# A change to a kernel

A Trainium2 kernel in raw Bass. Each change is traced through the code before it is run; then its result is given, and at the end why.

## The inputs

From the reference program:

~~~python
D_MODEL = 1024
BATCH = 1
SEQ = 512
DEPTH = 2
GRID_W = 64
CTX_LEN = 256
N_MIXERS = 2
CHUNK_A = 128
D_A = 2 * D_MODEL
GROUPS_A = 8
RET_HEADS = 4
RET_DK = D_MODEL // RET_HEADS
RET_DV = 2 * RET_DK
RET_CHUNK = 128
QK_W = RET_HEADS * RET_DK
V_W = RET_HEADS * RET_DV
B_IN_W = 2 * QK_W + 3 * V_W
ROPE_BASE = 10000.0
D_FF = 4 * D_MODEL
LN_EPS = 1e-5
DN_ALPHA = (2 * DEPTH) ** 0.25
DN_BETA = (8 * DEPTH) ** -0.25
N_A_LAYERS = (DEPTH + 1) // 2
N_B_LAYERS = DEPTH // 2
kernel_name = 'hybrid_gmlp_retention_deepnorm_dit'
_drawn_inputs = setup_inputs
def setup_inputs(seed: int = 0) -> dict:
    key = jax.random.key(seed)
    ks = jax.random.split(key, 26)
    f32 = jnp.float32
    def nrm(k, shape, scale=1.0):
        return jax.random.normal(k, shape, f32) * scale
    h_idx = jnp.arange(RET_HEADS, dtype=f32)
    decay_base = -(5.0 + h_idx) * jnp.log(2.0)
    return {
        'x': nrm(ks[0], (BATCH, SEQ, D_MODEL)),
        'c': nrm(ks[1], (BATCH, D_MODEL)),
        'ctx': nrm(ks[2], (BATCH, CTX_LEN, D_MODEL)),
        'c_ctx': nrm(ks[3], (D_MODEL,)),
        'ada_w': nrm(ks[4], (DEPTH, D_MODEL, 6 * D_MODEL), D_MODEL ** -0.5),
        'ada_b': nrm(ks[5], (DEPTH, 6 * D_MODEL), 0.02),
        'ln1_g': 1.0 + nrm(ks[6], (DEPTH, D_MODEL), 0.02),
        'ln1_b': nrm(ks[7], (DEPTH, D_MODEL), 0.02),
        'ln2_g': 1.0 + nrm(ks[8], (DEPTH, D_MODEL), 0.02),
        'ln2_b': nrm(ks[9], (DEPTH, D_MODEL), 0.02),
        'ffn_w1': nrm(ks[10], (DEPTH, D_MODEL, D_FF), D_MODEL ** -0.5),
        'ffn_w2': nrm(ks[11], (DEPTH, D_FF, D_MODEL), D_FF ** -0.5 * DN_BETA),
        'a_w_in': nrm(ks[12], (N_A_LAYERS, D_MODEL, 2 * D_A), D_MODEL ** -0.5),
        'a_b_in': nrm(ks[13], (N_A_LAYERS, 2 * D_A), 0.02),
        'a_ln_g': 1.0 + nrm(ks[14], (N_A_LAYERS, D_A), 0.02),
        'a_ln_b': nrm(ks[15], (N_A_LAYERS, D_A), 0.02),
        'a_w_s': nrm(ks[16], (N_A_LAYERS, GROUPS_A, CHUNK_A, CHUNK_A), CHUNK_A ** -0.5),
        'a_b_s': 1.0 + nrm(ks[17], (N_A_LAYERS, GROUPS_A, CHUNK_A), 0.02),
        'a_w_out': nrm(ks[18], (N_A_LAYERS, D_A, D_MODEL), D_A ** -0.5 * DN_BETA),
        'b_w_in': nrm(ks[19], (N_B_LAYERS, D_MODEL, B_IN_W), D_MODEL ** -0.5),
        'b_decay': jnp.broadcast_to(decay_base, (N_B_LAYERS, 2, RET_HEADS)) + nrm(ks[20], (N_B_LAYERS, 2, RET_HEADS), 0.05),
        'b_w_out': nrm(ks[21], (N_B_LAYERS, V_W, D_MODEL), V_W ** -0.5 * DN_BETA),
    }
def setup_inputs(seed=0):
    import zlib
    import numpy as np
    out = dict(_drawn_inputs(seed))
    spreads = {}
    factors = {'a_b_in': 8.0, 'a_ln_g': 8.0, 'a_ln_b': 8.0, 'a_b_s': 8.0}
    for name, (base, spread) in spreads.items():
        noise = np.random.default_rng([zlib.crc32(name.encode()), seed]).standard_normal(out[name].shape)
        drawn = base * np.exp(spread * noise) if base else spread * noise
        out[name] = jnp.asarray(drawn.astype(out[name].dtype))
    for name, factor in factors.items():
        out[name] = (out[name] * factor).astype(out[name].dtype)
    return out
~~~

## The kernel

This version passes the check below. Parts that the changes do not touch are left out, as marked.

~~~python
import math
from contextlib import ExitStack
import concourse.bass as bass
from concourse import mybir
F32 = mybir.dt.float32
F32R = mybir.dt.float32r
ACT = mybir.ActivationFunctionType
ALU = mybir.AluOpType
P = 128
D = 1024
KC = D // P
LAT, CTX = 4, 2
TILES0 = LAT + CTX
TOK0 = TILES0 * P
TOKL = LAT * P
HALF0 = TOK0 // 2
DEPTH = 2
# ... lines 18 to 20 left out
CH = 4
PIECES_A = 2048 // 512
PIECES_F = 4096 // 512
UNIT = 1024
RAW, SPL = 4, 2
SLOTS_M0, SLOTS_M1 = 8, 4
WIDE_M0, WIDE_M1 = 1024, 6 * D // (4096 // 512)
PIECES_MIXED = -(-2 * D // WIDE_M1)
# ... lines 29 to 34 left out
def _blocks(order, unit, half1, swept, phase=None):
# ... lines 36 to 49 left out
def _mod(group, units, rows=None):
# ... lines 51 to 71 left out
_V0 = _mod(0, range(8), 6) + [("cols0", 7, "D")]
_V0 += _mod(1, range(4)) + [("unit0", None, None)] + _mod(1, range(4, 8), 6) + [("cols1", 7, "D")]
_V0 += [("unit1", None, None), ("unit2", None, None)] + _mod(2, range(4)) + [(f"v{t}", t, "D") for t in range(3)]
_V0 += _mod(2, range(4, 8), 6) + [(f"v{t}", t, "D") for t in range(3, 6)] + [("cols2", 7, "D")]
_V = [("unit0", None, None)] + _mod(0, range(2)) + [("unit1", None, None)] + _mod(0, range(2, 4))
_V += [("unit2", None, None)] + _mod(0, range(4, 8), 6) + [(f"v{t}", t, "D") for t in range(6)] + [("cols0", 7, "D")]
_GMLP = []
# ... lines 79 to 85 stand in the diff
_HEAD = [("q0", 4, "D"), ("q1", 5, "D"), ("k0", 6, "D"), ("kc0", 2, "D"), ("k1", 7, "D"), ("kc1", 3, "D")]
_HEAD += _tokens("v", TILES0, 4)
_HEAD += [(f"s{t}", [6, 7, 4, 5, 6, 7][t], "A") for t in range(TILES0)]
_HEAD += _tokens("gf", LAT, 8) + [(f"of{t}", 4 + t, "D") for t in range(LAT)]
_HEAD += _tokens("gb", LAT, 12) + [("ob3", 7, "D"), ("ob2", 6, "D"), ("ob1", 5, "D"), ("y3", 7, "D"), ("ob0", 4, "D")]
_HEAD += [(f"y{t}", 4 + t, "D") for t in (2, 1, 0)]
PHASES = [
    ("v0", 1, _V0, dict(units=4, stage=2 * KC, full=2 * KC, mods=3)),
    ("v", 3, _V, dict(units=4, mods=1)),
    ("rowsum", 1, [("rs0", 4, "A"), ("rs1", 5, "A")], {}),
    ("gmlp", PIECES_A - 1, _GMLP + _down(TILES0, 4), dict(units=8, stage=2 * CH, full=2 * CH, add=2 * TILES0)),
# ... lines 97 to 103 stand in the diff
    ("ln0b", 1, _ln("ln0b"), dict(stage=2 * KC)),
    ("heads", HEADS - 1, _HEAD + _down(LAT, 16), dict(units=20, stage=18, full=16, add=2 * LAT)),
    ("headz", 1, _HEAD + _blocks(LN_ORDER["ln1a"], 16, HALF1["headz"], 1, "ln1a"),
     dict(units=20, stage=18, full=16, add=2 * LAT)),
    ("ln1a", 1, _ln("ln1a"), dict(stage=2 * KC)),
    ("ffn1a", 1, _FFN1 + _down(LAT, 4), dict(units=8, stage=CH, full=CH, add=2 * LAT)),
# ... lines 110 to 121 left out
BASE = {}
_sum = dict.fromkeys(PER["v"], 0)
for _n in ORDER:
    BASE[_n] = dict(_sum)
# ... lines 126 to 130 left out
def before(kind, phase, i=0):
    return i * PER[phase][kind] + BASE[phase][kind]
def step_of(phase, i, label):
    return count("step", phase, i, [s[0] for s in STEPS[phase]].index(label))
def drained(phase, i, label):
    steps = STEPS[phase]
    at = [s[0] for s in steps].index(label)
    who = steps[at][2]
    mine = [s[0] for s in steps if s[2] == who]
    if phase in ("heads", "headz"):
        for order in (("kc0", "kc1", "k0", "k1"), ("y2", "ob0")):
            if label in order:
                first = min(mine.index(x) for x in order)
                return who, count(who, phase, i, first + order.index(label))
    return who, count(who, phase, i, mine.index(label))
# ... lines 146 to 151 left out
    at = [s[0] for s in steps].index(label)
    bank = steps[at][1]
# ... lines 154 to 169 left out
def build(nc, w_units, mod0_units, mod1_units, xT_d, x_d, ctx_d, cols_d, cvec_d, wsT_d, bs_d, bv_d, ln_d, decay_d, dist_d, rope_d,
          small_d, out_d):
    keep = ExitStack()
    with keep:
        def sem(name):
            return keep.enter_context(nc.semaphore(name))
        def sb(name, shape, dt=F32, scope=keep):
            return scope.enter_context(nc.sbuf_tensor(name, shape, dt))
# ... lines 178 to 184 left out
        stage = sb("stage", [P, 2, 512])
# ... lines 186 to 190 left out
        NCOL = cols_d.shape[1]
        cols = sb("cols", [P, NCOL])
        scT = sb("scT", [P, KC, 32])
        cvec = sb("cvec", [P, KC, 2])
        modc = sb("modc", [P, DEPTH, 48, 2])
# ... lines 196 to 199 left out
        col1 = sb("col1", [P, KC, 2])
# ... lines 201 to 208 left out
        ADAB, LNC, BU, LNG, LNB = 0, 96, 160, 176, 192
# ... lines 210 to 215 left out
        act_hi0 = sb("act_hi0", [P, CH, TOK0], F32R, layer0)
        act_lo0 = sb("act_lo0", [P, CH, TOK0], F32R, layer0)
# ... lines 218 to 230 left out
        mod1 = sb("mod1", [P, SLOTS_M1, WIDE_M1], scope=in_ffn0)
# ... lines 232 to 234 left out
        macc = sb("macc", [P, 2, WIDE_M1], scope=in_ffn0)
# ... lines 236 to 261 left out
        bank = [keep.enter_context(nc.psum_tensor(f"bank{b}", [P, 512], F32)) for b in range(8)]
        w_in = [sem(f"w_in{s}") for s in range(RAW)]
        mod0_in = [sem(f"mod0_in{s}") for s in range(SLOTS_M0)]
        mod1_in = [sem(f"mod1_in{s}") for s in range(SLOTS_M1)]
# ... lines 266 to 277 left out
        act_drain = sem("act_drain")
        dve_drain = sem("dve_drain")
# ... lines 280 to 284 left out
        col_ready = sem("col_ready")
# ... lines 286 to 314 left out
        mod_used = sem("mod_used")
        COLS = {"ln0a": (colS, colB), "ln0b": (colS, colB), "ln1a": (colS1, colB1)}
        rows_d = nc.dram_tensor("gate_rows_d", (4, 2, D), F32).ap()
        DRAIN = {"A": act_drain, "D": dve_drain}
# ... lines 319 to 348 left out
        XL_BASE = {"ln0a": 0, "ln0b": 2, "ln1a": 4}
        FWD_W = [512, 512, 512, 384, 256, 128]
        BWD_W = [512, 512, 512, 384, 256, 128]
        COL_READY = {"ln0a": 4, "ln0b": 8, "ln1a": 12}
        UNIT_END = {
            "v0": ["unit0", "unit1", "unit2", f"v{TILES0 - 1}"],
# ... lines 355 to 360 stand in the diff
                      f"down0.{LAT - 1}", "unit18", f"down1.{LAT - 1}"],
        }
        for p, z in (("gmlp", "gmlpz"), ("ffn0", "ffn0z"), ("heads", "headz"), ("ffn1", "ffn1z")):
            UNIT_END[z] = UNIT_END[p][:-3]
# ... lines 365 to 367 left out
        def _(sp):
# ... lines 369 to 377 left out
            def mods1(n, used=None, i=0):
                if used is not None:
                    sp.wait_ge(mod_used, used)
                s = n % SLOTS_M1
                sp.dma_start(mod1[:, s, :], mod1_units[i * KC + n]).then_inc(mod1_in[s], 16)
            def store_gate(r, layer, part, groups):
                for v in range(groups):
                    sp.dma_start(rows_d[r, v, :].rearrange("(j p) -> p j", p=P),
                                 modc[:, layer, 8 * part:8 * part + 8, v], allow_slow_non_contiguous=True)                        .then_inc(rows_out, 16)
# ... lines 387 to 423 left out
            sp.wait_ge(dve_drain, drained("v0", 0, "cols2")[1])
# ... lines 425 to 433 left out
            sp.wait_ge(pe_step, step_of("v", 2, "rows0"))
# ... lines 435 to 437 left out
            sp.wait_ge(dve_drain, drained("v", 2, "cols0")[1])
            store_gate(1, 0, 5, 2)
            sp.wait_ge(rows_out, 32)
            load_gate(0, 2)
# ... lines 442 to 448 stand in the diff
            load_lnbc(lnbc0, 0)
            for n in range(SLOTS_M1):
                mods1(n)
                weights(at + n)
            at += RAW
# ... lines 454 to 471 stand in the diff
            sp.wait_ge(rows_out, 96)
            sp.wait_ge(dve_drain, drained("ffn0z", 0, f"down1.{LAT - 1}")[1])
            load_gate(2, 1)
            def weights_from(first, n):
                with nc.sync.Fori(0, n // RAW) as i:
# ... lines 477 to 486 left out
            sp.wait_ge(dve_drain, drained("headz", 0, "down1.0")[1])
# ... lines 488 to 490 left out
            sp.wait_ge(res_base, BASE_RES["ln1a"] + LAT)
# ... lines 492 to 501 left out
        def _(pe):
# ... lines 503 to 525 left out
            def token_units(phase, i, k0, name, tiles, ready=None, between=()):
                between = dict(between)
                for q in range(4):
# ... lines 529 to 531 left out
                    for t in range(tiles):
                        if q == 0:
                            free(phase, i, f"{name}{t}")
                        for kk in range(2):
# ... lines 536 to 539 left out
                            tt = slice(t * P, (t + 1) * P)
# ... lines 541 to 546 left out
            def down(phase, i, k0, tiles, a_hi, a_lo, ready, late=None, then=None):
                for half in range(2):
                    for q in range(2):
# ... lines 550 to 552 left out
                        def part(t, kks):
                            for kk in kks:
# ... lines 555 to 559 left out
                                tt = slice(t * P, (t + 1) * P)
# ... lines 561 to 564 left out
                        if late and half == 0:
                            first, last_t = late[:-1], late[-1]
# ... lines 567 to 594 left out
            def down_blocks(phase, k0, order, a_hi, a_lo, ready, ln_phase=None, late=None, then=None):
                banks = dict((x[0], x[1]) for x in STEPS[phase])
                seen = set()
                def part(t, half, q):
# ... lines 599 to 605 left out
                    for kk in range(2):
# ... lines 607 to 609 left out
                        tt = slice(t * P, (t + 1) * P)
# ... lines 611 to 641 left out
            def mods(phase, i, g, units, rows):
                buf, landed, slots, w = mod0, mod0_in, SLOTS_M0, WIDE_M0 // 2
                for n in units:
# ... lines 645 to 648 left out
                    pe.wait_ge(landed[s], 16 * (n // slots + 1) + 16 * trips * groups_before(phase, i, g))
                    for block in range(2):
                        tile = 32 * (2 * (n % 2) + block)
                        last = nc.tensor.matmul(bank[rows][tile:tile + 32, 0:w], scT[:, n, :],
# ... lines 653 to 660 stand in the diff
                    for v in range(2):
                        tile = 32 * (2 * block + v)
                        last = nc.tensor.matmul(bank[4][tile:tile + 32, 0:w], ones[:, 0:32],
                                                macc[:, v, block * w:(block + 1) * w], start=True, stop=True,
                                                tile_position=(0, tile))
                last.then_inc(pe_step, 1)
            def mod_columns(phase, i, g, src, b):
                pe.wait_ge(*named(drained(phase, i, f"rows{g}")))
# ... lines 669 to 674 left out
            def ln(phase, g, kcs):
                t0, t1 = LN_GROUPS[phase][g]
                if g == 0:
                    pe.wait_ge(xn_ready, XN_BASE[phase] + (t1 - t0))
                else:
                    pe.wait_ge(xn_ready, XN_BASE[phase] + LN_ACT[phase])
                    pe.wait_ge(xn_last, XL_BASE[phase] + len(LN_ORDER[phase]) - LN_ACT[phase])
                for kc in kcs:
                    free(ln_in(phase, g, kc), 0, f"ln{g}.{kc}")
                    b, at = ln_at(phase, g, kc)
                    for t in range(t0, t1):
                        last = nc.tensor.transpose(bank[b][:, at + (t - t0) * P:at + (t - t0 + 1) * P],
                                                   res(t)[:, kc * P:(kc + 1) * P], ident[:, :])
                    last.then_inc(pe_step, 1)
# ... lines 689 to 717 left out
            for p in range(PIECES_A):
# ... lines 719 to 731 left out
                def ready(c, t):
                    if t in (0, 3):
                        pe.wait_ge(stage_lo, count("stage", phase, i, 2 * c + t // 3))
                if phase == "gmlp":
                    down(phase, i, CH, TILES0, act_hi0, act_lo0, ready)
                else:
                    down_blocks(phase, CH, LN_ORDER["ln0a"], act_hi0, act_lo0, ready, "ln0a")
            ln("ln0a", 0, range(2, 4))
            def ffn0(phase, p, first=False):
                for c in range(CH):
# ... lines 742 to 759 stand in the diff
            def head(phase, h, n):
                fresh = n == 0
                feature_unit(phase, h, 0, [("q0", 0, TOKL)], ("ln0b", TOKL) if fresh else None,
                             ln_between("ln0b") if fresh else None)
# ... lines 764 to 768 left out
                for t in range(TILES0):
                    free(phase, h, f"s{t}")
                    tt = slice(t * P, (t + 1) * P)
# ... lines 772 to 777 left out
                for t in range(LAT):
                    free(phase, h, f"of{t}")
                    pe.wait_ge(stage_lo, count("stage", phase, h, 6 + 2 + t))
                    pe.wait_ge(*named(drained(phase, h, "v5")))
# ... lines 782 to 808 left out
                def ready(c, t):
# ... lines 810 to 841 left out
            def ffn1(phase, p, first=False):
# ... lines 843 to 846 left out
                def ready(c, t):
# ... lines 848 to 858 left out
        def _(act):
            def split_hi(phase, i, k, used):
                if isinstance(i, int) and count("units", phase, i, k) > TOTAL["units"]:
                    return
                s, value = unit_in(phase, i, k)
                act.wait_ge(w_in[s], value)
                if used is not None:
                    act.wait_ge(pe_step, used)
                nc.scalar.activation(halves_of(phase, k)[0], raw[:, s, :], ACT.Copy).then_inc(hi_done, 1)
            def stage_split(phase, i, j, out, width):
                q = BASE[phase]["stage"] + j
                src = stage[:, q % 2, 0:width]
                if len(out.shape) == 3:
                    src = src.rearrange("p (a b) -> p a b", a=out.shape[1])
                nc.scalar.activation(out, src, ACT.Copy).then_inc(stage_hi, 1)
            def used_unit(phase, i, k):
                return step_of(phase, i, UNIT_END[phase][k])
# ... lines 876 to 883 left out
            def ln(phase, last_phase, next_phase):
                for n, t in enumerate(LN_ORDER[phase][:LN_ACT[phase]]):
                    act.wait_ge(nbias_ready, NB_BASE[phase] + n + 1)
                    nc.scalar.activation(res(t), res(t), ACT.Identity, bias=nbias[:, n:n + 1], scale=rstd[:, t:t + 1])\
                        .then_inc(xn_ready, 1)
                    if n == (0 if last_phase == "headz" else LN_ACT[phase] - 1):
                        split_hi(next_phase, 0, 1, used_unit(last_phase, 0, PER[last_phase]["units"] - 4))
                act.wait_ge(col_ready, COL_READY[phase])
                scale, shift = COLS[phase]
                for g, (t0, t1) in enumerate(LN_GROUPS[phase]):
                    v, w = (0 if t0 < LAT else 1), (t1 - t0) * P
                    for kc in range(0, KC, 2):
                        m = (KC * g + kc) // 2
                        q = BASE[phase]["stage"] + 2 * m
                        odd = kc + 1
                        act.wait_ge(pe_step, step_of(ln_in(phase, g, odd), 0, f"ln{g}.{odd}"))
                        act.wait_ge(stage_lo, q - 3 if m >= 2 else BASE[phase]["stage"])
                        b, at = ln_at(phase, g, kc)
                        nc.scalar.activation(stage[:, m % 2, 0:w], bank[b][:, at:at + w], ACT.Identity,
                                             bias=shift[:, kc, v:v + 1], scale=scale[:, kc, v:v + 1])\
                            .then_inc(act_drain, 1)
                        b, at = ln_at(phase, g, odd)
                        nc.scalar.activation(hT_hi[:, odd, t0 * P:t1 * P], bank[b][:, at:at + w], ACT.Identity,
                                             bias=shift[:, odd, v:v + 1], scale=scale[:, odd, v:v + 1])\
                            .then_inc(stage_hi, 1)
                        act.wait_ge(act_drain, drained(ln_in(phase, g, kc), 0, f"ln{g}.{kc}")[1])
                        nc.scalar.activation(hT_hi[:, kc, t0 * P:t1 * P], stage[:, m % 2, 0:w], ACT.Copy)\
                            .then_inc(stage_hi, 1)
                act.wait_ge(stage_lo, BASE[phase]["stage"] + 2 * KC)
# ... lines 913 to 937 left out
            def gelus(phase, i, at):
                for t in range(TILES0):
                    act.wait_ge(dve_drain, drained(phase, i, f"v{t}")[1])
# ... lines 941 to 951 left out
            for h in range(2):
                act.wait_ge(pe_step, step_of("rowsum", 0, f"rs{h}"))
                nc.scalar.activation(rowsum[:, 4 * h:4 * h + 4, :].rearrange("p a b -> p (a b)"), bank[4 + h][:, :],
                                     ACT.Copy).then_inc(act_drain, 1)
# ... lines 956 to 958 left out
            for p in range(PIECES_A):
                phase, i = ("gmlp", p) if p < PIECES_A - 1 else ("gmlpz", 0)
                begin = before("step", phase, i)
                for c in range(CH):
                    split_hi(phase, i, c + 1, begin if c == 0 else used_unit(phase, i, c - 1))
                    for g in range(2):
# ... lines 965 to 967 left out
                        act.wait_ge(stage_full, before("full", phase, i) + j - 1)
                        nc.scalar.activation(rbuf[:, q % 2, 0:HALF0], bank[6 + g][:, 0:HALF0], ACT.Gelu,
                                             bias=cols[:, BU + CH * p + c:BU + CH * p + c + 1]).then_inc(act_drain, 1)
                    for g in range(2):
                        j = 2 * c + g
                        act.wait_ge(stage_full, count("full", phase, i, j))
                        stage_split(phase, i, j, act_hi0[:, c, g * HALF0:(g + 1) * HALF0], HALF0)
                if phase == "gmlp":
                    down_splits(phase, i, CH)
                else:
# ... lines 978 to 986 stand in the diff
                    if phase == "ffn1a" and c == 0:
                        split_hi(phase, i, 2, step_of("headz", 0, "down0.0"))
                        split_hi(phase, i, 3, step_of("headz", 0, "unit18"))
                    elif c and not (phase == "ffn1a" and c < 3):
                        split_hi(phase, i, c + 1, used_unit(phase, i, c - 1))
                    if c == CH - 1 and phase in LAST:
                        for k in range(CH + 1, 2 * CH):
                            split_hi(phase, i, k, None)
                    for g in range(groups):
                        j = groups * c + g
                        q = BASE[phase]["stage"] + j
                        act.wait_ge(pe_step, step_of(phase, i, f"up{c}.{g}"))
                        act.wait_ge(stage_full, before("full", phase, i) + (j - 1))
                        b = bank[6 + g] if groups == 2 else bank[4 + c]
                        nc.scalar.activation(rbuf[:, q % 2, 0:width], b[:, 0:width], ACT.Relu).then_inc(act_drain, 1)
                    for g in range(groups):
# ... lines 1003 to 1016 stand in the diff
            ln("ln0b", "ffn0z", "heads")
            def head(phase, i, h):
                split_hi(phase, i, 2, used_unit(phase, i, 0))
                act.wait_ge(stage_full, before("full", phase, i))
                act.dma_start(dec[:, :, :], dist_d).then_inc(dec_in, 16)
                split_hi(phase, i, 3, used_unit(phase, i, 1))
                for d in range(2):
                    act.wait_ge(stage_full, count("full", phase, i, d))
                    stage_split(phase, i, d, q_hi[:, d, :], TOKL)
                split_hi(phase, i, 4, used_unit(phase, i, 2))
                for d in range(2):
                    act.wait_ge(dve_drain, drained(phase, i, f"kc{d}")[1])
                    stage_split(phase, i, 2 + d, k_hi[:, d, TOKL:TOK0], CTX * P)
                split_hi(phase, i, 5, used_unit(phase, i, 3))
                for d in range(2):
                    act.wait_ge(stage_full, count("full", phase, i, 2 + d))
# ... lines 1033 to 1044 left out
                for t in range(TILES0):
                    act.wait_ge(pe_step, step_of(phase, i, f"s{t}"))
                    nc.scalar.activation(scr[:, t, :], bank[[6, 7, 4, 5, 6, 7][t]][:, :], ACT.Copy)\
                        .then_inc(act_drain, 1)
                for n, (at, w) in enumerate(zip([0, 512] + FWD_AT, FWD_W)):
                    act.wait_ge(stage_full, count("full", phase, i, 4 + n))
# ... lines 1051 to 1096 left out
        def _(dve):
            tt = nc.vector.tensor_tensor
            ts = nc.vector.tensor_scalar
            stt = nc.vector.scalar_tensor_tensor
            def f32(ap):
                return ap.bitcast(F32)
            def split_lo(phase, i, k):
                if isinstance(i, int) and count("units", phase, i, k) > TOTAL["units"]:
                    return
                dve.wait_ge(hi_done, count("units", phase, i, k))
                s, _ = unit_in(phase, i, k)
                hi, lo = halves_of(phase, k)
                tt(lo, raw[:, s, :], f32(hi), ALU.subtract).then_inc(lo_done, 1)
            def stage_lo_part(phase, i, j, out, hi, width):
                q = BASE[phase]["stage"] + j
                dve.wait_ge(stage_hi, count("stage", phase, i, j))
                src = stage[:, q % 2, 0:width]
                if len(out.shape) == 3:
                    src = src.rearrange("p (a b) -> p a b", a=out.shape[1])
                tt(out, src, f32(hi), ALU.subtract).then_inc(stage_lo, 1)
# ... lines 1117 to 1122 left out
            def mod_columns(phase, i, g, b, n, out, bias):
                dve.wait_ge(pe_step, step_of(phase, i, f"cols{g}"))
                src = bank[b][:, 0:n * P].rearrange("p (j par b r) -> p par b j r", j=n, par=2, b=2)
                tt(out, src[:, 0, :, :, 0:2], bias.unsqueeze(3).to_broadcast([P, 2, n, 2]), ALU.add)\
                    .then_inc(mod_step, 1)
                dve.wait_ge(mod_step, before("mods", phase, i) + (g + 1))
                tt(out, out, src[:, 1, :, :, 0:2], ALU.add).then_inc(dve_drain, 1)
            def mod(layer, part):
                return modc[:, layer, 8 * part:8 * part + 8, :]
            cr = [0]
            def columns(phase, layer, shift, scale, ln_row):
                g = cols[:, LNC + 8 * ln_row:LNC + 8 * ln_row + 8].unsqueeze(2).to_broadcast([P, 8, 2])
                b = cols[:, LNC + 8 * ln_row + 8:LNC + 8 * ln_row + 16].unsqueeze(2).to_broadcast([P, 8, 2])
                col_scale, col_shift = COLS[phase]
                ts(col1[:, :, :], mod(layer, scale), 1.0, None, ALU.add).then_inc(col_ready, 1)
                dve.wait_ge(col_ready, cr[0] + 1)
                tt(col_scale[:, :, :], col1[:, :, :], g, ALU.mult).then_inc(col_ready, 1)
                tt(col_shift[:, :, :], col1[:, :, :], b, ALU.mult).then_inc(col_ready, 1)
                dve.wait_ge(col_ready, cr[0] + 3)
                tt(col_shift[:, :, :], col_shift[:, :, :], mod(layer, shift), ALU.add).then_inc(col_ready, 1)
                cr[0] += 4
            def statistics(sources, s, done, at=0, between=None):
                for n, src in enumerate(sources):
                    last = nc.vector.bn_stats(out=bst[:, s, at + n, :], in_=src)
                last.then_inc(stat_step, 1)
                if between:
                    between()
# ... lines 1150 to 1154 left out
                ts(veps[:, s:s + 1], mv[:, s, 1:2], EPS, None, ALU.add).then_inc(var_ready, 1)
            def normalise(phase, t, ready):
                dve.wait_ge(rstd_ready, BASE_STAT[phase] + t + 1)
                ts(res(t), res(t), mv[:, t, 0:1], rstd[:, t:t + 1], ALU.subtract, ALU.mult).then_inc(ready, 1)
# ... lines 1159 to 1164 left out
            def ln_pair(phase, g, kc):
                scale, shift = COLS[phase]
# ... lines 1167 to 1174 left out
                dve.wait_ge(stage_lo, q - 2 if m >= 2 else BASE[phase]["stage"])
                b, at = ln_at(phase, g, odd)
                stt(part, bank[b][:, at:at + w], scale[:, odd, v:v + 1], hi, ALU.mult, ALU.subtract)\
                    .then_inc(dve_drain, 1)
                dve.wait_ge(stage_hi, count("stage", phase, 0, j + 1))
                src = stage[:, m % 2, 0:w]
                tt(hT_lo[:, kc, t0 * P:t1 * P], src, f32(hT_hi[:, kc, t0 * P:t1 * P]), ALU.subtract)\
                    .then_inc(stage_lo, 1)
                dve.wait_ge(dve_drain, drained(ln_in(phase, g, odd), 0, f"ln{g}.{odd}")[1])
# ... lines 1184 to 1194 left out
                e = BASE[phase]["add"] + half * tiles + t
                dve.wait_ge(pe_step, step_of(phase, i, f"down{half}.{t}"))
                if not (isinstance(i, int) and e + i * PER[phase]["add"] < 2):
                    dve.wait_ge(res_added, count("add", phase, i, half * tiles + t) - 2)
                tt(gy[:, e % 2, :], bank[t][:, :], gate_of(t)[:, half * 512:(half + 1) * 512], ALU.mult)\
                    .then_inc(dve_drain, 1)
            def down(phase, i, k0, tiles, then=None):
                if phase != "heads":
                    split_lo(phase, i, k0 + 1)
                split_lo(phase, i, k0 + 2)
                if then:
                    then()
                for t in range(tiles):
                    drain(phase, i, 0, t, tiles)
                split_lo(phase, i, k0 + 3)
                split_lo(phase, i, k0 + 4)
                for t in range(tiles):
                    drain(phase, i, 1, t, tiles)
# ... lines 1213 to 1250 left out
            def final_blocks(phase):
# ... lines 1252 to 1256 left out
                def shift(t, c):
# ... lines 1258 to 1296 left out
            def split_mods(g):
                m = modc[:, 0, 0:16, :].rearrange("p (b g j) v -> p g b j v", b=2, g=2)[:, g]
                bias = cols[:, ADAB:ADAB + 16].rearrange("p (b g j) -> p g b j", b=2, g=2)[:, g]
# ... lines 1300 to 1329 left out
            def mods_of(i, layer, c, n):
                return (modc[:, layer, bass.ds(c, n), :].rearrange("p (b j) v -> p b j v", b=2),
                        cols[:, bass.ds(c + (ADAB + 48 * layer), n)].rearrange("p (b j) -> p b j", b=2))
# ... lines 1333 to 1356 left out
            def normalise_v(p):
                for t in range(TILES0):
# ... lines 1359 to 1361 left out
                    ts(c, c, mv[:, t, 0:1], rstd[:, t:t + 1], ALU.subtract, ALU.mult).then_inc(xn_ready, 1)
            normalise_v(0)
            dve.wait_ge(act_drain, before("A", "gmlp"))
            dve.wait_ge(const_in, N_CONST + 32)
            dve.wait_ge(gate_in, 32)
            for p in range(PIECES_A):
                phase, i = ("gmlp", p) if p < PIECES_A - 1 else ("gmlpz", 0)
                for c in range(CH):
# ... lines 1370 to 1372 left out
                    if c:
                        dve.wait_ge(dve_drain, drained(phase, i, f"s{c - 1}.1")[1])
# ... lines 1375 to 1377 left out
                    for h in range(2):
# ... lines 1379 to 1383 left out
                        stt(st3, bank[4 + h][:, 0:HALF0].rearrange("p (a b) -> p a b", a=3),
                            cols[:, LNG + n:LNG + n + 1], dcol[:, :].unsqueeze(1).to_broadcast([P, 3, P]),
                            ALU.mult, ALU.add).then_inc(dve_drain, 1)
                        dve.wait_ge(dve_drain, drained(phase, i, f"s{c}.{h}")[1])
                        dve.wait_ge(act_drain, drained(phase, i, f"u{c}.{h}")[1])
                        tt(st, st, rbuf[:, q % 2, 0:HALF0], ALU.mult).then_inc(stage_full, 1)
                    for h in range(2):
                        at = (slice(None), c, slice(h * HALF0, (h + 1) * HALF0))
                        stage_lo_part(phase, i, 2 * c + h, act_lo0[at], act_hi0[at], HALF0)
                if phase == "gmlp":
                    down(phase, i, CH, TILES0, lambda: normalise_v(p + 1))
# ... lines 1395 to 1424 stand in the diff
                        split_lo(phase, i, 3)
                    elif c and not (phase == "ffn1a" and c < 3):
                        split_lo(phase, i, c + 1)
                    if c == CH - 1 and phase in LAST:
# ... lines 1429 to 1436 stand in the diff
                        st = stage_slot(phase, i, j, width)
                        dve.wait_ge(act_drain, drained(phase, i, f"up{c}.{g}")[1])
                        r = rbuf[:, q % 2, 0:width]
                        tt(st, r, r, ALU.mult).then_inc(stage_full, 1)
                    for g in range(groups):
                        at = (slice(None), c, slice(g * width, (g + 1) * width))
# ... lines 1443 to 1465 stand in the diff
            dve.wait_ge(dec_in, 32)
            dve.wait_ge(lg_dve, 6)
            def head(phase, i, h):
                def rotate(r, a, b, scale, j, at_q):
# ... lines 1470 to 1472 left out
                    stt(rbuf[:, 0, :], t1, scale, cos, ALU.mult, ALU.mult).then_inc(rope_step, 1)
                    stt(rbuf[:, 1, :], t2, scale, sin, ALU.mult, ALU.mult).then_inc(rope_step, 1)
                    dve.wait_ge(rope_step, h * 4 + (2 * r + 2))
                    st = stage_slot(phase, i, j, TOKL)
                    tt(st, rbuf[:, 0, :], rbuf[:, 1, :], ALU.subtract).then_inc(stage_full, 1)
                    dve.wait_ge(stage_full, count("full", phase, i, at_q))
                    stt(rbuf[:, 0, :], t1, scale, sin, ALU.mult, ALU.mult).then_inc(dve_drain, 1)
                    stt(rbuf[:, 1, :], t2, scale, cos, ALU.mult, ALU.mult).then_inc(dve_drain, 1)
                    dve.wait_ge(dve_drain, drained(phase, i, b[0])[1])
                    st = stage_slot(phase, i, j + 1, TOKL)
                    tt(st, rbuf[:, 0, :], rbuf[:, 1, :], ALU.add).then_inc(stage_full, 1)
# ... lines 1484 to 1491 left out
                for d in range(2):
                    dve.wait_ge(pe_step, step_of(phase, i, f"kc{d}"))
                    ts(stage_slot(phase, i, 2 + d, CTX * P), bank[2 + d][:, 0:CTX * P], DK ** -0.5, None, ALU.mult)\
                        .then_inc(dve_drain, 1)
# ... lines 1496 to 1578 left out
        def _(pool):
# ... lines 1580 to 1591 left out
                    pool.wait_ge(res_added, count("add", phase, i, j) - 2 * tiles)
                r = res(t)[:, half * 512:(half + 1) * 512]
                gt(r, r, gy[:, e % 2, :], ALU.add).then_inc(res_added, 1)
            def add(phase, i, tiles):
                for half in range(2):
                    for t in range(tiles):
                        add_one(phase, i, half, t, tiles)
            def add_blocks(phase, ln_phase, adds):
                order = LN_ORDER[ln_phase]
                def add_block(j):
                    t, half = order[j // 2], j % 2
                    e = BASE[phase]["add"] + j
                    pool.wait_ge(dve_drain, drained(phase, 0, f"down{half}.{t}")[1])
                    pool.wait_ge(res_added, before("add", phase))
# ... lines 1606 to 1612 left out
            def ln(phase, k, lnbc, tiles):
                pool.wait_ge(lnbc_scaled, k + 1)
                pool.wait_ge(stage_lo, before("stage", phase) + 2 * KC)
                for t in range(tiles):
                    for h in range(2):
                        c = slice(h * 512, (h + 1) * 512)
                        gt(res(t)[:, c], res(t)[:, c], lnbc[:, 0, c], ALU.mult).then_inc(res_mul, 1)
                        pool.wait_ge(res_mul, 2 * (BASE_RES[phase] - TILES0 + t) + h + 1)
                        last = gt(res(t)[:, c], res(t)[:, c], lnbc[:, 1, c], ALU.add)
                    last.then_inc(res_base, 1)
            nc.gpsimd.memset(scT[:, :, :], 0.0).then_inc(sc_zero, 1)
# ... lines 1624 to 1626 left out
            for t in range(TILES0):
                nc.gpsimd.tensor_scalar(res(t), res(t), ALPHA, None, ALU.mult).then_inc(res_base, 1)
            pool.wait_ge(pool_const, 2)
            for t in range(TILES0):
                power("v", 0, t, t)
            pool.wait_ge(res_base, BASE_RES["ln0a"])
            for p in range(PIECES_A - 1):
                add("gmlp", p, TILES0)
# ... lines 1635 to 1641 stand in the diff
            pool.wait_ge(res_base, BASE_RES["ln1a"])
            def head_powers(h):
                for t in range(LAT):
                    power("heads", h, t, t)
# ... lines 1646 to 1659 left out
def kernel(**inputs):
# ... lines 1661 to 1691 left out
    def columns(v):
        return v.reshape(-1, P).T
# ... lines 1694 to 1731 left out
~~~

## The check

Each version is built for the chip and then run in the instruction-level simulator with its race detector on. The run must end, and the outputs must be finite and agree with the reference within bounds. A version can fail by a data race, a semaphore race, a deadlock, NaN or inf, wrong values, a read of memory that it has not written, or a refusal by the build. The simulator fills memory that was never written with NaN and refuses most reads of bytes that still belong to an earlier tile.

## Change 1, to the kernel above

~~~diff
--- before.py
+++ after.py
@@ -79,7 +79,8 @@
 for _c in range(CH):
     _GMLP += [(f"u{_c}.0", 6, "A"), (f"u{_c}.1", 7, "A"), (f"s{_c}.0", 4, "D"), (f"s{_c}.1", 5, "D")]
 _UP0 = [[(f"up{c}.{g}", 6 + g, "A") for g in range(2)] for c in range(CH)]
-_FFN0 = _UP0[0] + _UP0[1] + _UP0[2] + _UP0[3] + [("rows0", 4, "A")]
+_UPS = _UP0[0] + _UP0[1] + _UP0[2] + _UP0[3]
+_FFN0 = _UPS + [("rows0", 4, "A")]
 _COLS = [("cols0", 6, "D")]
 _DOWN0 = _down(TILES0, 4)
 _FFN1 = [(f"up{c}.0", 4 + c, "A") for c in range(CH)]
@@ -97,7 +98,8 @@
     ("gmlpz", 1, _GMLP + _blocks(LN_ORDER["ln0a"], 4, HALF1["gmlpz"], TILES0 - 1, "ln0a"),
      dict(units=8, stage=2 * CH, full=2 * CH, add=2 * TILES0)),
     ("ln0a", 1, _ln("ln0a"), dict(stage=2 * KC)),
-    ("ffn0", PIECES_F - 1, _FFN0 + _DOWN0[:1] + _COLS + _DOWN0[1:], dict(units=8, stage=2 * CH, full=2 * CH, add=2 * TILES0,
+    ("ffn0a", 1, _UPS + _DOWN0, dict(units=8, stage=2 * CH, full=2 * CH, add=2 * TILES0)),
+    ("ffn0", PIECES_F - 2, _FFN0 + _DOWN0[:1] + _COLS + _DOWN0[1:], dict(units=8, stage=2 * CH, full=2 * CH, add=2 * TILES0,
                                                          mods=1)),
     ("ffn0z", 1, _FFN0 + _COLS + _blocks(LN_ORDER["ln0b"], 4, HALF1["ffn0z"], TILES0 - 1, "ln0b"),
      dict(units=8, stage=2 * CH, full=2 * CH, add=2 * TILES0, mods=1)),
@@ -355,6 +357,7 @@
             "v": ["unit0", "unit1", "unit2", f"v{TILES0 - 1}"],
             "gmlp": [f"u{c}.1" for c in range(CH)] + ["unit4", f"down0.{TILES0 - 1}", "unit6", f"down1.{TILES0 - 1}"],
             "ffn0": [f"up{c}.1" for c in range(CH)] + ["unit4", f"down0.{TILES0 - 1}", "unit6", f"down1.{TILES0 - 1}"],
+            "ffn0a": [f"up{c}.1" for c in range(CH)] + ["unit4", f"down0.{TILES0 - 1}", "unit6", f"down1.{TILES0 - 1}"],
             "ffn1": [f"up{c}.0" for c in range(CH)] + ["unit4", f"down0.{LAT - 1}", "unit6", f"down1.{LAT - 1}"],
             "heads": ["q0", "q1", "kc0", "kc1", "unit4", "unit5", "unit6", f"v{TILES0 - 1}", "unit8", "unit9",
                       "unit10", f"gf{LAT - 1}", "unit12", "unit13", "unit14", f"gb{LAT - 1}", "unit16",
@@ -442,7 +445,7 @@
             with nc.sync.Fori(0, PIECES_A - 1) as i:
                 for k in range(8):
                     weights(at + RAW + k, i, 8)
-            at = BASE["ffn0"]["units"]
+            at = BASE["ffn0a"]["units"]
             for u in range(at - RAW, at):
                 weights(u)
             sp.wait_ge(pe_step, step_of("gmlpz", 0, "s3.1"))
@@ -454,18 +457,19 @@
             sp.wait_ge(rows_out, 64)
             sp.wait_ge(dve_drain, drained("gmlpz", 0, f"down1.{TILES0 - 1}")[1])
             load_gate(1, 2)
-            def piece(phase, i, p, units):
+            def piece(p, units):
                 for k in range(8):
                     weights(at + k, p, 8)
-                    for n in {1: (0, 1), 2: (2, 3), 3: (4, 5), 4: (6, 7)}.get(k, ()):
-                        if n < units:
-                            mods1(SLOTS_M1 + n, p * KC + (n + 1), p)
-            with nc.sync.Fori(0, PIECES_F - 1) as i:
-                piece("ffn0", i, i, KC)
+                    for n in units.get(k, ()):
+                        mods1(SLOTS_M1 + n, p * KC + (n + 1), p)
+            piece(0, {})
+            at += 8
+            with nc.sync.Fori(0, PIECES_F - 2) as i:
+                piece(i, {1: (0, 1), 2: (2, 3), 3: (4, 5), 4: (6, 7)})
             sp.wait_ge(res_base, BASE_RES["ln0a"] + TILES0)
             load_lnbc(lnbc0, 2)
             sp.dma_start(rope[:, :, :], rope_d).then_inc(rope_in, 16)
-            piece("ffn0z", 0, PIECES_F - 1, KC - SLOTS_M1)
+            piece(PIECES_F - 2, {0: (0, 1), 1: (2, 3, 4, 5), 2: (6, 7, 8, 9), 3: (10, 11)})
             sp.wait_ge(dve_drain, drained("ffn0z", 0, "cols0")[1])
             store_gate(2, 1, 2, 1)
             store_gate(3, 1, 5, 1)
@@ -653,8 +657,8 @@
                                                 buf[:, s, block * w:(block + 1) * w], start=n < 2, stop=n >= KC - 2,
                                                 tile_position=(0, tile))
                     last.then_inc(pe_step, 1)
-            def mod_sums(phase, i, p):
-                pe.wait_ge(mod_used, p * KC + KC)
+            def mod_sums(phase, i):
+                pe.wait_ge(mod_used, PIECES_F * KC if phase == "ffn0z" else i * KC + KC)
                 free(phase, i, "rows0")
                 w = WIDE_M1 // 2
                 for block in range(2):
@@ -742,18 +746,19 @@
                     fresh = first and c == 0
                     feature_unit(phase, p, c, [(f"up{c}.0", 0, HALF0), (f"up{c}.1", HALF0, TOK0)],
                                  ("ln0a", TOKL) if fresh else None, ln_between("ln0a") if fresh else None)
-                mod_sums(phase, p, PIECES_F - 1 if phase == "ffn0z" else p)
+                if not first:
+                    mod_sums(phase, p)
                 def turn():
                     mod_columns(phase, p, 0, rows1, 6)
                 def ready(c, t):
                     if t in (0, 3):
                         pe.wait_ge(stage_lo, count("stage", phase, p, 2 * c + t // 3))
-                if phase == "ffn0":
-                    down(phase, p, CH, TILES0, act_hi0, act_lo0, ready, then=turn)
+                if phase != "ffn0z":
+                    down(phase, p, CH, TILES0, act_hi0, act_lo0, ready, then=None if first else turn)
                 else:
                     down_blocks(phase, CH, LN_ORDER["ln0b"], act_hi0, act_lo0, ready, "ln0b", then=turn)
-            ffn0("ffn0", 0, True)
-            with nc.tensor.Fori(1, PIECES_F - 1) as p:
+            ffn0("ffn0a", 0, True)
+            with nc.tensor.Fori(0, PIECES_F - 2) as p:
                 ffn0("ffn0", p)
             ffn0("ffn0z", 0)
             ln("ln0b", 0, range(2, 4))
@@ -978,9 +983,9 @@
                     act.wait_ge(gm_step, CH * PIECES_A)
                     for k in range(CH + 1, 2 * CH):
                         split_hi(phase, i, k, step_of(phase, i, "s3.1"))
-                    split_hi("ffn0", 0, 0, used_unit(phase, i, CH - 1))
+                    split_hi("ffn0a", 0, 0, used_unit(phase, i, CH - 1))
             scale_lnbc(0, lnbc0)
-            ln("ln0a", "gmlpz", "ffn0")
+            ln("ln0a", "gmlpz", "ffn0a")
             def ffn(phase, i, groups, width, a_hi):
                 begin = before("step", phase, i)
                 for c in range(CH):
@@ -1003,14 +1008,15 @@
                         j = groups * c + g
                         act.wait_ge(stage_full, count("full", phase, i, j))
                         stage_split(phase, i, j, a_hi[:, c, g * width:(g + 1) * width], width)
-                    if phase.startswith("ffn0") and c == CH - 1:
+                    if phase in ("ffn0", "ffn0z") and c == CH - 1:
                         mod_rows(phase, i, 0, rows1[:, :], 4, begin)
                 if phase == "ffn0z":
                     split_hi("heads", 0, 0, used_unit(phase, i, CH - 1))
                 if phase not in LAST:
                     down_splits(phase, i, CH)
                     split_hi(phase, i, 2 * CH + 1, used_unit(phase, i, 2 * CH - 1))
-            with nc.scalar.Fori(0, PIECES_F - 1) as p:
+            ffn("ffn0a", 0, 2, HALF0, act_hi0)
+            with nc.scalar.Fori(0, PIECES_F - 2) as p:
                 ffn("ffn0", p, 2, HALF0, act_hi0)
             ffn("ffn0z", 0, 2, HALF0, act_hi0)
             scale_lnbc(1, lnbc0)
@@ -1395,30 +1401,38 @@
                 else:
                     for k in range(CH + 1, 2 * CH):
                         split_lo(phase, i, k)
-                    split_lo("ffn0", 0, 0)
+                    split_lo("ffn0a", 0, 0)
                     down_blocks(phase, "ln0a")
             ln_split("ln0a", {1: lambda: second_half("gmlpz", 5, "ln0a"), 2: lambda: normalise("ln0a", 5),
-                              3: lambda: split_lo("ffn0", 0, 1)})
-            def mod_products(phase, i, p, n, vectors):
-                s = n % SLOTS_M1
+                              3: lambda: split_lo("ffn0a", 0, 1)})
+            def mod_products(phase, i, n, vectors):
+                first = PIECES_F * KC - 2 * KC if phase == "ffn0z" else i * KC
+                s, kc = n % SLOTS_M1, n % KC
                 if n == 0:
                     dve.wait_ge(pe_step, step_of(phase, i, "rows0") - PER["ffn0"]["step"])
-                dve.wait_ge(mod1_in[s], p * (16 * KC // SLOTS_M1) + 16 * (n // SLOTS_M1 + 1))
-                if n:
-                    dve.wait_ge(mod_used, p * KC + n)
+                dve.wait_ge(mod1_in[s], first * (16 // SLOTS_M1) + 16 * (n // SLOTS_M1 + 1))
+                if kc:
+                    dve.wait_ge(mod_used, first + n)
                 for v in reversed(range(vectors)):
-                    if n == 0:
-                        last = ts(macc[:, v, :], mod1[:, s, :], scT[:, n, v:v + 1], None, ALU.mult)
+                    acc = macc[:, v if phase == "ffn0" else n // KC, :]
+                    if kc == 0:
+                        last = ts(acc, mod1[:, s, :], scT[:, kc, v:v + 1], None, ALU.mult)
                     else:
-                        last = stt(macc[:, v, :], mod1[:, s, :], scT[:, n, v:v + 1], macc[:, v, :], ALU.mult, ALU.add)
+                        last = stt(acc, mod1[:, s, :], scT[:, kc, v:v + 1], acc, ALU.mult, ALU.add)
                 last.then_inc(mod_used, 1)
-            def mod1_columns(phase, i, p):
+            def mod1_columns(phase, i):
                 dve.wait_ge(pe_step, step_of(phase, i, "cols0"))
-                out, bias = mods_of(p, 1, p * 6, 6)
-                src = bank[6][:, 0:3 * P].rearrange("p (j b v r) -> p b j v r", j=3, b=2, v=2)
-                tt(out, src[:, :, :, :, 0], bias.unsqueeze(3).to_broadcast([P, 2, 3, 2]), ALU.add).then_inc(dve_drain, 1)
+                if phase == "ffn0":
+                    out, bias = mods_of(i, 1, i * 6, 6)
+                    bias = bias.unsqueeze(3).to_broadcast([P, 2, 3, 2])
+                    src = bank[6][:, 0:3 * P].rearrange("p (j b v r) -> p b j v r", j=3, b=2, v=2)
+                else:
+                    out = modc[:, 1, 36:48, 0].rearrange("p (g b j) -> p g b j", g=2, b=2)
+                    bias = cols[:, ADAB + 48 + 36:ADAB + 48 + 48].rearrange("p (g b j) -> p g b j", g=2, b=2)
+                    src = bank[6][:, 0:3 * P].rearrange("p (j b g r) -> p g b j r", j=3, b=2, g=2)
+                tt(out, src[:, :, :, :, 0], bias, ALU.add).then_inc(dve_drain, 1)
             def ffn(phase, i, groups, width, a_hi, a_lo, tiles, vectors=0):
-                p = PIECES_F - 1 if phase == "ffn0z" else i
+                each = 4 if phase == "ffn0z" else 2
                 for c in range(CH):
                     if phase == "ffn1a" and c == 0:
                         split_lo(phase, i, 2)
@@ -1429,8 +1443,8 @@
                         for k in range(CH + 1, 2 * CH):
                             split_lo(phase, i, k)
                     if vectors:
-                        mod_products(phase, i, p, 2 * c, vectors)
-                        mod_products(phase, i, p, 2 * c + 1, vectors)
+                        for n in range(each * c, each * c + each):
+                            mod_products(phase, i, n, vectors)
                     for g in range(groups):
                         j = groups * c + g
                         q = BASE[phase]["stage"] + j
@@ -1443,23 +1457,25 @@
                         stage_lo_part(phase, i, groups * c + g, a_lo[at], a_hi[at], width)
                 if phase == "ffn0z":
                     split_lo("heads", 0, 0)
-                    mod1_columns(phase, i, p)
+                    mod1_columns(phase, i)
                 if phase not in LAST:
-                    down(phase, i, CH, tiles, (lambda: mod1_columns(phase, i, p)) if phase == "ffn0" else None)
+                    down(phase, i, CH, tiles, (lambda: mod1_columns(phase, i)) if phase == "ffn0" else None)
                     split_lo(phase, i, 2 * CH + 1)
-            dve.wait_ge(act_drain, before("A", "ffn0"))
+            dve.wait_ge(act_drain, before("A", "ffn0a"))
             dve.wait_ge(gate_in, 64)
+            ffn("ffn0a", 0, 2, HALF0, act_hi0, act_lo0, TILES0)
             with nc.vector.Fori(0, PIECES_MIXED) as p:
                 ffn("ffn0", p, 2, HALF0, act_hi0, act_lo0, TILES0, 2)
-            with nc.vector.Fori(PIECES_MIXED, PIECES_F - 1) as p:
+            with nc.vector.Fori(PIECES_MIXED, PIECES_F - 2) as p:
                 ffn("ffn0", p, 2, HALF0, act_hi0, act_lo0, TILES0, 1)
             dve.wait_ge(dve_drain, before("D", "ffn0z"))
             columns("ln0b", 1, 0, 1, 2)
-            columns("ln1a", 1, 3, 4, 4)
             ffn("ffn0z", 0, 2, HALF0, act_hi0, act_lo0, TILES0, 1)
             down_blocks("ffn0z", "ln0b")
             ln_split("ln0b", {1: lambda: second_half("ffn0z", 5, "ln0b"), 2: lambda: normalise("ln0b", 5),
                               3: lambda: split_lo("heads", 0, 1)})
+            dve.wait_ge(dve_drain, drained("ffn0z", 0, "cols0")[1])
+            columns("ln1a", 1, 3, 4, 4)
             dve.wait_ge(act_drain, before("A", "heads"))
             dve.wait_ge(gate_in, 80)
             dve.wait_ge(rope_in, 16)
@@ -1635,7 +1651,8 @@
             add_blocks("gmlpz", "ln0a", 2 * TILES0)
             ln("ln0a", 0, lnbc0, TILES0)
             pool.wait_ge(res_base, BASE_RES["ln0b"])
-            with nc.gpsimd.Fori(0, PIECES_F - 1) as p:
+            add("ffn0a", 0, TILES0)
+            with nc.gpsimd.Fori(0, PIECES_F - 2) as p:
                 add("ffn0", p, TILES0)
             add_blocks("ffn0z", "ln0b", 2 * TILES0)
             ln("ln0b", 1, lnbc0, LAT)
~~~

### Trace

1. The hunks in order:
- `_UPS` is split out of `_FFN0`; the lists themselves are unchanged.
- `PHASES` gains `ffn0a`, one trip with no `rows0` or `cols0`; `ffn0` drops to PIECES_F-2 = 6 trips; `ffn0z` stays.
- `UNIT_END["ffn0a"]` is added.
- SP: `at` is based on `ffn0a`, and `piece` takes a table of mod loads (`w_in`, `mod1_in`, `mod_used`, `mod1` slots).
- PE: `mod_sums` gets a new `mod_used` bound and is skipped in `ffn0a`; the loop becomes Fori(0, 6).
- ACT: phase names change, a peeled `ffn0a` is added, and `mod_rows` runs only for `ffn0` and `ffn0z`.
- DVE: `mod_products` covers 16 units in `ffn0z`, with `macc[:, n // KC]`; `mod1_columns` gets a second form writing `modc[:, 1, 36:48, 0]`; `columns("ln1a", ...)` moves behind `ffn0z`.
- Pool: a peeled `add("ffn0a", 0, TILES0)`.

2. Do the weight indices still cover every unit? Let B = BASE["ffn0a"]["units"]. After the priming, `at` is B+4. `piece(0, {})` loads B+4..B+11. Then `at += 8`, and trips 0..5 load B+12+8i..B+19+8i, ending at B+59. `piece(PIECES_F - 2, ...)` with p=6 loads B+60..B+67. That is contiguous, and the last four are the prefetch for heads. `piece` reads `at` when called, so the reassignment reaches it.

3. Mod loads. Units 0..3 are primed. Trip i loads `mod1_units[8i+4 .. 8i+11]` after `mod_used` reaches 8i+n+1, meaning the unit four earlier in that slot was used. Trips 0..5 reach unit 51. The last piece uses n = 0..11 with p=6, giving units 52..63. DVE's `first` in `ffn0z` is 64-16 = 48, so it waits 48*4 + 16*(n//4+1): 208 for n=0, where each slot has had 12 earlier loads (192) plus its own. For n=15 it is 256, which is 16 loads. The counts agree.

4. Can SP and DVE block each other in `ffn0z`? The SP table is {0:(0,1), 1:(2..5), 2:(6..9), 3:(10,11)}. At k=1, n=5 waits for 48+6, so products 0..5. Products 4 and 5 run in c=1, need the k=0 loads, and follow `split_lo` of unit 2, loaded in the preceding piece. At k=2, n=9 waits for 48+10: products 8 and 9 in c=2, behind unit 3, also loaded earlier. In c=3 DVE splits units 4..7; unit 7's load is at k=3, after that wait, which c=2 has already satisfied. Products 14 and 15 use loads n=10 and 11, which need products 10 and 11. Nothing printed closes a cycle.

5. `macc`. In `ffn0z`, n=0..7 accumulate into slot 0 and n=8..15 into slot 1. The n=0 wait `step_of(phase, i, "rows0") - PER["ffn0"]["step"]` is trip 5's `rows0`, so both slots are free of PE's reads. For `kc` nonzero, `mod_used` >= 48+n orders each accumulation behind its predecessor; n=8 starts a fresh slot. In trip 0 of `ffn0` the same expression lands on a step inside `ffn0a`, already reachable. PE waits for 64 in `ffn0z`, and DVE issues products 12..15 ahead of the up3 handling, after c=2. This holds.

6. Banks at the join `ffn0a` to `ffn0`. The body of `free` is left out. `rows0` goes to bank 4, whose earlier user is down1.4. For banks 6 and 7, PE's down in `ffn0a` waits `stage_lo` for every c, which follows ACT's `act_drain` and DVE's `stage_full` for each up. The up banks are therefore drained before PE re-enters `ffn0`, whatever `free` computes for a register trip. Parities also hold: 8 stages and 12 adds per phase keep `q % 2` and `e % 2`.

7. `mod1_columns`, `ffn0` form. Piece i fills columns 6i..6i+5 in both last-axis entries through `bias.unsqueeze(3).to_broadcast([P, 2, 3, 2])`. Trips 0..5 therefore write `modc[:, 1, 0:36, 0:2]`. From trip 3 on, v=1 comes from stale `macc[:, 1, :]`, which is finite.

8. `mod1_columns`, `ffn0z` form. `mod_sums` puts slot v at partition 32*(2*block+v), so after the transpose g selects piece 6 or 7. Output (g b j) is column 36+6g+3b+j, matching the unit layout. Bias columns 84..95 end at LNC = 96. All operands are [P, 2, 2, 3], legal for VectorE with one PSUM input. The values for v=0 are right. The destination, however, is `modc[:, 1, 36:48, 0]` alone: entry 1 of columns 36..47 is not stored.

9. Who stores `modc[:, 1, 36:48, 1]`? Before the change, trips 6 and 7 of the old form stored it along with entry 0, from a stale but finite accumulator. Now slot 1 of `macc` belongs to piece 7, and the new form is the only store into those columns for layer 1. No printed line clears `modc`; the printed Pool memset names `scT`. Lines 1624 to 1626 and parts of the DVE stream are left out, so an unseen clear cannot be excluded, but the earlier form had no need of one.

10. Who reads those bytes? `store_gate(3, 1, 5, 1)` takes columns 40..47 with groups=1, so entry 0 only. `store_gate(2, 1, 2, 1)` takes columns 16..23. `columns("ln0b", 1, 0, 1, 2)` takes columns 0..15, fully written. `columns("ln1a", 1, 3, 4, 4)` runs `ts(col1[:, :, :], mod(layer, scale), 1.0, None, ALU.add)`, and `mod` returns `modc[:, layer, 8 * part:8 * part + 8, :]`. With scale part 4 that is columns 32..39, both entries. Columns 36..39, entry 1, are four fp32 words on each partition with no visible writer.

11. Does the moved call's wait cover that? `dve.wait_ge(dve_drain, drained("ffn0z", 0, "cols0")[1])` orders the new store of entry 0 before the read. It cannot supply entry 1. The shift, part 3, is columns 24..31 and fully written, so the scale operand is the fault.

12. Would the unwritten half matter to the output? `ln1a` appears to serve only the latent tiles, so its columns with v=1 would probably never reach `out_d`. The instruction nevertheless reads all sixteen entries. The check covers unwritten reads as well as the final output, so unused results do not rescue it.

13. Weighing: the unit indices, mod slots, semaphore counts and bank reuse close on the printed lines. The remaining fault is met on every schedule at the `ts` into `col1` for `ln1a`, which reads `modc[:, 1, 36:40, 1]` after its only visible writer was narrowed to entry 0. The forecast is a read of never-written memory. The remaining chance of a pass rests on an unseen clear of `modc`.

Verdict before the run: it reads memory that it has not written, or goes out of bounds (chance of passing: 12 in 100).

### Result

The version read memory that it had not written, or went out of bounds.

~~~text
RuntimeError: Attempt to read data for sbuf tensor modc (id: 22) accessed memory that's partially uninitialized
~~~

## Trying a fix

Steps 8 to 10 found it: modc is partially uninitialized because the ffn0z form of mod1_columns writes `modc[:, 1, 36:48, 0]`, while columns("ln1a") reads both entries of columns 32 to 39. The repair stores entry 1 beside it, so every later whole-part read is covered.

~~~diff
--- before.py
+++ after.py
@@ -1431,4 +1431,6 @@
                     bias = cols[:, ADAB + 48 + 36:ADAB + 48 + 48].rearrange("p (g b j) -> p g b j", g=2, b=2)
                     src = bank[6][:, 0:3 * P].rearrange("p (j b g r) -> p g b j r", j=3, b=2, g=2)
+                    other = modc[:, 1, 36:48, 1].rearrange("p (g b j) -> p g b j", g=2, b=2)
+                    tt(other, src[:, :, :, :, 0], bias, ALU.add)
                 tt(out, src[:, :, :, :, 0], bias, ALU.add).then_inc(dve_drain, 1)
             def ffn(phase, i, groups, width, a_hi, a_lo, tiles, vectors=0):
~~~

All of `modc[:, 1, 36:48, :]` is now written before columns("ln1a"). The added add has the old operands' shapes and precedes the counted one on VectorE, whose `dve_drain` increment covers both, as `mod_products` does; no count or space changes. Entry 1 gets the latent value, likely unused. The remaining risk is a later fault that the stopped run hid, in the moved `columns` call or the layer 1 tail. Chance of passing: 85 in 100.

The patched version passed the check.

The run confirms that giving entry 1 a writer removes the fault, though the patched version was not run on a chip. The patch gives the refused words a writer: the added add stands before the counted one on VectorE and brings no new wait. Of the printed code only `columns("ln1a", 1, 3, 4, 4)` uses the values that it stores, and no printed consumer needs that entry of its results, so on those lines it only quiets the check and leaves the output as it was. It gives up no part of the change, but costs one more VectorE instruction that stores vector 0's values as entry 1. The other printed reads of columns 36 to 47 take entry 0, so no further place needs mending.

## Why change 1 failed

The deciding rule is that a VectorE instruction's read of unwritten SBUF memory is refused, whether or not its result is used. It comes from the check's text and the message. Before the change the old `mod1_columns` stored both entries for piece 6, which protected the read.

On a chip stale words would reach only entry 1 of the `ln1a` columns. No printed consumer needs that entry, so only the checker objects (not run).

The trace in hindsight. The forecast was right. Step 10 decided it, with step 8 supplying the narrowed store and step 9 the missing writer.

The recount agrees: 12 of the 16 words are written, the mod loads run to unit 63, and the DVE waits run from 208 to 256.

The result settles the doubt in step 9: no left-out line fills all of those words of `modc` before the read. The patched version fits the guess in step 12 that "columns with v=1 would probably never reach" the output: entry 1 now holds vector 0's values where the first kernel had sums from a stale accumulator, and both pass. It does not prove that guess.

Step 6 rested on the left-out body of `free`, steps 9 and 12 on unseen clears and consumers. The trace named no second fault, and the patched version met none.

To carry over. When a change narrows a store to one entry of an axis, take every later read of that tensor and check that none still spans the entry that lost its writer, even where the value computed from it is unused.
